# A change to a kernel

A Trainium2 kernel in raw Bass. Each change is traced through the code before it is run; then its result is given, and at the end why.

## The inputs

From the reference program:

~~~python
D_MODEL = 1024
BATCH = 1
SEQ = 512
DEPTH = 2
HEAD_DIM = 64
D_RNN = D_MODEL // 2
H_RNN = D_RNN // HEAD_DIM
RNN_BLOCK = D_RNN // H_RNN
CONV_W = 4
RG_C = 8.0
H_FOX = (D_MODEL // 2) // HEAD_DIM
FOX_W = H_FOX * HEAD_DIM
H_SB = D_MODEL // HEAD_DIM
SB_W = H_SB * HEAD_DIM
D_FF = 11 * D_MODEL // 4
Q_BLOCK = 128
RMS_EPS = 1e-6
N_EVEN = (DEPTH + 1) // 2
N_ODD = DEPTH // 2
HY_IN = 2 * D_RNN + 3 * FOX_W + H_FOX
HY_MIX = D_RNN + FOX_W
DEPTH_2 = 1
GRID_W = 64
CTX_LEN = 256
CHUNK = 128
RET_HEADS = 4
RET_DK = 128
RET_DV = 128
ML_HEADS = 4
ML_DH = 128
RET_W = RET_HEADS * RET_DK
RET_VW = RET_HEADS * RET_DV
ML_W = ML_HEADS * ML_DH
N_ML_GATES = 4 * ML_HEADS
FFN_HIDDEN = -((-8 * D_MODEL) // (3 * 256)) * 256
ROPE_BASE = 10000.0
EPS = 1e-6
IN_WIDTHS = (RET_W, RET_W, RET_VW, RET_VW, ML_W, ML_W, ML_W, ML_W, N_ML_GATES, D_MODEL, D_MODEL)
IN_COLS = sum(IN_WIDTHS)
_drawn_inputs = setup_inputs
def setup_inputs(seed=0):
    out = dict(first_inputs(seed))
    for name, value in second_inputs(seed + 1).items():
        if name != "x":
            out[name + "_2"] = value
    return out
def setup_inputs(seed=0):
    import zlib
    import numpy as np
    out = dict(_drawn_inputs(seed))
    spreads = {}
    factors = {'rg_gate_b': 8.0,
     'fox_qk_norm': 4.487,
     'b_ada_2': 2.796,
     'norm1_gain_2': 7.507,
     'norm2_gain_2': 8.0,
     'final_gain_2': 2.834}
    for name, (base, spread) in spreads.items():
        noise = np.random.default_rng([zlib.crc32(name.encode()), seed]).standard_normal(out[name].shape)
        drawn = base * np.exp(spread * noise) if base else spread * noise
        out[name] = __import__('jax').numpy.asarray(drawn.astype(out[name].dtype))
    for name, factor in factors.items():
        out[name] = (out[name] * factor).astype(out[name].dtype)
    return out
~~~

## The kernel

This version passes the check below. Parts that the changes do not touch are left out, as marked.

~~~python
from contextlib import ExitStack
import numpy as np
import concourse.bass as bass
from concourse import mybir
P = 128
D, S, SC = 1024, 512, 256
KT = D // P
FF = 2816
FT = FF // P
UNIT = 2048
UC = 256
FOXH, SBH, HD = 8, 16, 64
# ... lines 13 to 16 left out
F32, F32R = mybir.dt.float32, mybir.dt.float32r
ALU, ACT, AX = mybir.AluOpType, mybir.ActivationFunctionType, mybir.AxisListType.X
VCOLS = {}
_n = 0
for _name, _k in (("ffn0", 8), ("ffn1", 8), ("ffn2", 8), ("ffn3", 8), ("mix0", 8), ("mix1", 8), ("norm1", 8),
                  ("norm2", 8), ("final", 8), ("b_ada", 48), ("conv_w", 16), ("conv_b", 4), ("gate_b", 8),
                  ("soft", 12), ("qk", 2), ("fox_b", 1), ("ml_b", 2), ("cond", 16)):
    VCOLS[_name] = (_n, _k)
    _n += _k
NVEC = _n
N_ADA, ADA_PER = 24, 8
FFN_IN, FFN_OUT = 22, 12
FFN_UNITS = FFN_IN + FFN_OUT
FFN_CHUNKS = (8, 8, 6)
U_FFN = [0, 49, 83, 133, 209]
U_HY, U_HYO, U_SB, U_SBO, U_B2, U_B2O = 34, 45, 117, 129, 167, 205
N_UNITS = 243
class Tally:
    def __init__(self, sem):
        self.sem, self.n = sem, 0
    def up(self, k=1):
        self.n += k
        return self.sem, k
    def now(self):
        return self.sem, self.n
HY_VISITS = ([("feat", (n, i)) for n in ("u", "q", "k", "gate") for i in range(2)] + [("gates", ("f", 0))]
             + [("tok", ("v", i)) for i in range(2)])
SB_VISITS = [(kind, (n, i)) for i in range(4) for n, kind in (("q", "feat"), ("k", "feat"), ("v", "tok"))]
def sb_halves(h):
    v = 3 * (h // 4) + 3
    return [[(v, 0), (v, 1)], [(v + 1, 0)], [(v + 1, 1), (v + 2, 0)], [(v + 2, 1)]][h % 4] if v < len(SB_VISITS) else []
B2_VISITS = [(kind, (n, i)) for n, kind, k in (
    ("crk", "ctok", 2), ("crv", "ctok", 2), ("cmk", "ctok", 2), ("cmv", "ctok", 2), ("cmg", "cgates", 1),
    ("rk", "feat", 2), ("rq", "feat", 2), ("rv", "tok", 2), ("mg", "gates", 1), ("mk", "feat", 2), ("mv", "tok", 2), ("mq", "feat", 2),
# ... lines 51 to 57 stand in the diff
FFN_NORM = ("ffn0", "ffn1", "ffn2", "ffn3", "norm2")
def build(nc, A):
    ctx = ExitStack()
    with ctx:
        def sb(name, shape, dt=F32):
            return ctx.enter_context(nc.sbuf_tensor("sb_" + name, shape, dt))
        def layout(tag, items):
            with ExitStack() as phase:
                return {n: phase.enter_context(nc.sbuf_tensor(f"{tag}_{n}", s, dt)) for n, s, dt in items}
        def sem(name):
            return ctx.enter_context(nc.semaphore(name))
        PS = ctx.enter_context(nc.psum_tensor("PS", [P, 8, 512], F32))
        XT = sb("XT", [P, KT, S])
        HH, HL = sb("HH", [P, KT, S], F32R), sb("HL", [P, KT, S], F32R)
        RAW = [sb(f"RAW{s}", [P, UNIT]) for s in range(2)]
        WH = [sb(f"WH{s}", [P, UNIT], F32R) for s in range(2)]
        WL = [sb(f"WL{s}", [P, UNIT], F32R) for s in range(2)]
        VEC = sb("VEC", [P, NVEC])
        IDENT, ONES = sb("IDENT", [P, P]), sb("ONES", [P, P])
        EPSC = sb("EPSC", [P, 1])
        SQT, SSACC, RINV = sb("SQT", [P, 2, S]), sb("SSACC", [P, S]), sb("RINV", [P, S])
        HT = sb("HT", [P, 2, S])
        SPT = sb("SPT", [P, 8, 12])
        MOD = sb("MOD", [P, 48, 2])
        CSC = sb("CSC", [P, 3, KT])
        QKG = sb("QKG", [P, 2])
        RCOL = sb("RCOL", [P, TB])
# ... lines 85 to 89 left out
        ff = layout("ff", [("GH", [P, FT, S], F32R), ("GL", [P, FT, S], F32R), ("ADAW", [P, 1024], F32), ("ACC", [P, 2, UC], F32)])
# ... lines 91 to 107 left out
        gr = layout("gr", lead + [("HOLE", [P, 4, S], F32), ("IG", [P, S + SC], F32), ("FG", [P, S + SC], F32)])
        rw = layout("rw", lead + [("QF", [P, 2, S], F32), ("POS", [P, S], F32), ("HOLE", [P, S], F32), ("GATES", [P, 2, S + SC], F32),
                                  ("REL", [P, 896], F32), ("MX", [P, 896], F32), ("SM", [P, TB, S], F32), ("KS", [P, 4, P], F32), ("ST", [P, 2, P], F32)])
        mw = layout("mw", lead + [("MO", [P, 4, S], F32), ("QW", [P, 2, S], F32), ("HOLE", [P, S], F32), ("F", [P, S + SC], F32), ("GM", [P, S + SC], F32),
                                  ("AB", [P, S + SC], F32), ("SEL", [P, 8, P], F32), ("GCOL", [P, 6, 36], F32), ("ONE", [P, S], F32),
                                  ("MSK", [P, 2, P], F32), ("KS", [P, 2, 2, P], F32)])
        ml = layout("ml", lead[:2] + [("W0", [P, TB, S], F32), ("C0", [P, 4, S], F32)] + lead[4:6] + [("W1", [P, TB, S], F32), ("RG", [P, 4, S], F32)])
        po = layout("po", [("MH", [P, KT, S], F32R), ("YH", [P, KT, S], F32R), ("YL", [P, KT, S], F32R), ("ML", [P, KT, S], F32R),
                           ("CT", [P, KT, SC], F32), ("BG", [P, 8, S], F32)])
        def col(name, i=0, n=1, rows=P):
            c = VCOLS[name][0] + i
            return VEC[0:rows, c:c + n]
        def gain_of(name, t):
            return VEC[:, :].rearrange("p (n o) -> p n o", o=1)[:, t + VCOLS[name][0], :]
        def f32(ap):
            return ap.bitcast(F32)
        raw_loaded = [sem(f"raw_loaded{s}") for s in range(2)]
        T = {n: Tally(sem(n)) for n in (
            "vec_in", "small_in", "x_upd", "const_in", "ada_in", "ada_step", "ada_mm", "ada_mod", "mod_ready", "small", "act_step", "dve_step", "pool_step",
            "w_hi", "w_lo", "visit_done", "evac", "sq_ready", "ss_acc", "ss_sum", "rms_ready", "ht_ready", "hh_ready",
            "h_ready", "rcol_mm", "rcol_ready", "a_ready", "silu_ready", "g_scaled", "g_mul", "gelu_ready", "gh_ready", "g_ready", "out_stored",
            "xc_ready", "rg_mm", "rg_sig", "rg_at", "rg_b2", "rg_sq", "y_f32", "y_hi", "y_ready", "up_clear",
            "qk_sq", "qk_ss", "qk_rms", "qk_norm", "f_abs", "f_ln", "c_ready", "c_hi", "c_lo", "fx_const", "sb_const", "sb_sl", "sb_half", "sb_half_out",
            "fx_s", "fx_max", "fx_exp", "fx_p", "fx_t", "fx_pt", "fx_o",
            "sb_z", "sb_ln", "sb_tri", "sb_exp", "sb_o",
            "csq", "css_acc", "css_sum", "crms", "cht", "chh", "ch_ready", "rope_sw", "rope_done",
# ... lines 134 to 140 stand in the diff
        V0 = {"hy": U_HY, "sb": U_SB, "b2": U_B2}
        EV = {"hy": 0, "sb": len(HY_VISITS)}
        EV["b2"] = EV["sb"] + len(SB_VISITS)
        def ev(k):
            return EV["b2"] + 1 + k - sum(kind == "up" for kind, _ in B2_VISITS[:k])
        RES = {"ffn0": 0, "hy": 1, "ffn1": 2, "ffn2": 3, "sb": 4, "ffn3": 5, "b2": 6, "ffn4": 7}
        Y0 = {"hy": 0, "sb": 8, "b2": 16}
        OFF = {0: 0, 1: 512, 3: 896, 2: 1024}
        def zs(h):
            return PS[:, 3 * (h % 2):3 * (h % 2) + 3, :].rearrange("p b c -> p (b c)")
        def PX(h):
            return hy["R"] if h % 2 == 0 else hy["I"]
        def LA(m):
            return SPT[:, 6, m:m + 1]
        def LAN(m):
            return SPT[:, 6, 4 + m:5 + m]
        def SQC(t):
            return SQT[:, t % 2, 0:SC]
        SSC, RINC = HT[:, 0, 0:SC], HT[:, 1, 0:SC]
        DSUM = mw["KS"][:, :, :, :].rearrange("p a b c -> p (a b c)")
        WM = (ml["W0"], ml["W1"])
        def C0N(k):
            return ml["C0"][:, k // 2, 256 * (k % 2):256 * (k % 2) + 256]
        def hy_bank(k):
            return 2 * k if k < 4 else 4 + 2 * (k % 2)
        def bank(k):
            if k < V_RET:
                return 2 * (k % 4)
            if k < V_ML:
                return 4 + 2 * (k % 2)
            if V_UP <= k < V_UP + 4:
                return 2 + 4 * ((k - V_UP) % 2)
            return 6 if k < V_UP else 2 * (k - V_UP - 6)
        def span(d, j):
            return (P * j, S) if d == 0 else (0, P * (j + 1))
        @block.sync
# ... lines 177 to 191 stand in the diff
            sp.wait_ge(*T["out_stored"].now())
        @block.gpsimd
        def _(pool):
            def const(dst, src):
                pool.dma_start(dst, src).then_inc(*T["const_in"].up(16))
            def conditioning(f):
                def half(u, h):
                    pool.dma_start(ADAW[:, :], A["w_ada"][u, :, 1024 * h:1024 * h + 1024]).then_inc(*T["ada_in"].up(16))
                if f:
                    pool.wait_ge(T["ada_step"].sem, 16 * ADA_PER * f)
                half(ADA_PER * f, 0)
                with pool.Fori(0, ADA_PER - 1) as i:
                    pool.wait_ge(T["ada_step"].sem, 16 * i + (16 * ADA_PER * f + 8))
                    half(i + ADA_PER * f, 1)
                    pool.wait_ge(T["ada_step"].sem, 16 * i + (16 * ADA_PER * f + 16))
                    half(i + (ADA_PER * f + 1), 0)
# ... lines 208 to 213 stand in the diff
            const(hy["BD"][:, :, :], A["c_gates"])
            const(hy["B64"][:, :], A["c_b64"])
            const(hy["PT"][:, 1, 2, 0:P], A["c_causal"])
            const(hy["PT"][:, 1, 0:2, :], A["c_sel_fox"])
            pool.wait_ge(T["visit_done"].sem, U_FFN[1])
            conditioning(1)
            conditioning(2)
            pool.wait_ge(T["ada_mod"].sem, N_ADA)
            pool.wait_ge(T["visit_done"].sem, U_SB)
            for n, (name, src) in enumerate((("TRI", "c_tri"), ("NONE", "c_negones"), ("MASK", "c_strict"))):
                const(sbm["W"][:, 0, P * n:P * n + P], A[src])
            pool.wait_ge(T["visit_done"].sem, U_FFN[3] + 1)
            const(b2["CT"][:, :, :], A["ctx"])
            pool.wait_ge(T["visit_done"].sem, U_B2)
            const(b2["ROPE"][:, :, :], A["c_rope"])
            pool.wait_ge(T["rope_done"].sem, 8)
            pool.wait_ge(T["visit_done"].sem, U_B2 + V_RET)
            const(rw["REL"][:, :], A["c_rel"])
            const(rw["POS"][:, :], A["c_pos"])
            pool.wait_ge(T["rt_out"].sem, 4)
            const(mw["SEL"][:, :, :], A["c_sel_ml"])
            const(mw["MSK"][:, :, :], A["c_msk_ml"])
        @block.scalar
        def _(act):
            st, sm = T["act_step"], T["small"]
            def split_hi(slot, free):
                if free is not None:
                    act.wait_ge(T["visit_done"].sem, free)
# ... lines 242 to 247 stand in the diff
                u = base + off
                free = per * i + (base + off - 1)
                act.wait_ge(raw_loaded[u % 2], per * 8 * i + 16 * (u // 2 + 1))
                split_hi(u % 2, free if not isinstance(free, int) or free > 0 else None)
            def logs_table():
                act.preload_act_table_set("natural_log_exp_and_others")
            def root_inverse(dst, src, width):
                act.activation(dst, src, ACT.Ln, scale=1.0 / width, bias=EPSC[:, 0:1]).then_inc(*st.up())
                act.wait_ge(*st.now())
                return act.activation(dst, dst, ACT.Exp, scale=-0.5)
            def inverse(m):
                logs_table()
                act.wait_ge(T["ss_sum"].sem, m + 1)
                root_inverse(RINV[:, :], PS[:, 4, :], D).then_inc(*T["rms_ready"].up())
            def high_x(name, t):
                act.activation(HH[:, t, :], XT[:, t, :], ACT.Copy, scale=gain_of(name, t)).then_inc(*T["hh_ready"].up())
            def norm(m, shift=None):
                inverse(m)
                if m != N_NORM["final"]:
                    high_parts(m, shift, 0, KT)
            def high_parts(m, shift, k0, k1):
                for kt in range(k0, k1):
                    act.wait_ge(T["ht_ready"].sem, 8 * (m - N_LATE) + kt + 1)
                    if shift is None:
                        ins = act.activation(HH[:, kt, :], HT[:, kt % 2, :], ACT.Copy)
                    else:
                        ins = act.activation(HH[:, kt, :], HT[:, kt % 2, :], ACT.Identity, bias=shift(kt))
                    ins.then_inc(*T["hh_ready"].up())
            def ffn(n, shift=None, lead=None, tail=None, aside=None):
# ... lines 277 to 301 left out
                with act.Fori(1, FFN_IN // 2) as i:
# ... lines 303 to 307 left out
            def residual(r, u0, chunks, loop, then=None, aside=None):
                def group(i, j):
                    for c in range(chunks):
                        if not (isinstance(i, int) and u0 + chunks * (2 * i + j) + c + 1 >= N_UNITS):
# ... lines 312 to 320 left out
                if loop:
                    with act.Fori(0, 2) as i:
# ... lines 323 to 328 left out
            def feat(dst, i, b, func=ACT.Copy, scale=1.0):
                for m in range(2):
                    last = act.activation(dst[:, 2 * i + m, :], PS[:, b + m, :], func, scale=scale)
                return last
            def tok(dst, i, b, blocks=TB, scale=1.0):
                for t in range(0, blocks, 2):
                    last = act.activation(dst[:, t:t + 2, UC * i:UC * i + UC],
                                          PS[:, b + t // 2, :].rearrange("p (t c) -> p t c", t=2), ACT.Copy, scale=scale)
                return last
            act.dma_start(VEC[:, :], A["vec"]).then_inc(*T["vec_in"].up(16))
            for dst, name in ((IDENT, "c_ident"), (ONES, "c_ones"), (CEX, "c_cex")):
                act.dma_start(dst[:, :], A[name]).then_inc(*T["small_in"].up(16))
            act.wait_ge(T["vec_in"].sem, 16)
            act.activation(CS[:, :], col("cond", 0, 16), ACT.Silu).then_inc(*T["cond_ready"].up())
# ... lines 343 to 361 left out
            def gate(g, dst):
                for m in range(4):
                    act.wait_ge(T["rg_mm"].sem, 4 * g + m + 1)
                    act.activation(dst[:, m, :], PS[:, m, :], ACT.Sigmoid, bias=col("gate_b", 4 * g + m)).then_inc(*T["rg_sig"].up())
            def squares(t0):
                act.wait_ge(T["evac"].sem, 4 if t0 < 4 else 6)
                for t in (t0, t0 + 1):
                    src = (hy["Q"] if t < 4 else hy["K"])[:, t % 4, :]
                    if t >= 2:
                        act.wait_ge(T["qk_ss"].sem, t - 1)
                    act.activation(SQT[:, t % 2, :], src, ACT.Square).then_inc(*T["qk_sq"].up())
# ... lines 373 to 457 left out
            for n, name in enumerate(("TRI", "NONE", "MASK")):
# ... lines 459 to 506 left out
                if c == 1:
                    logs_table()
                    act.wait_ge(T["css_sum"].sem, 1)
                    root_inverse(RINC, PS[:, 0, 0:SC], D).then_inc(*T["crms"].up())
                if c == 10:
                    for t in range(KT):
                        act.wait_ge(T["cht"].sem, t + 1)
                        if t == 0:
                            act.wait_ge(T["visit_done"].sem, U_FFN[3] + FFN_IN + 10)
                        act.activation(hc["HCH"][:, t, :], SQC(t), ACT.Identity, bias=MOD[:, t, 1:2]).then_inc(*T["chh"].up())
                    act.wait_ge(T["ch_ready"].sem, KT)
            ffn(3, tail=context_squares, aside=context)
            rots = [0]
            def prepare(k):
                split(U_B2 + k + 1)
            def take(k):
                (name, i), b = B2_VISITS[k][1], bank(k)
                act.wait_ge(T["visit_done"].sem, U_B2 + k + 1)
                if name in ("rq", "rk"):
                    scale = P ** -0.5 if name == "rk" else 1.0
                    for m in range(2):
                        if rots[0]:
                            act.wait_ge(T["rope_done"].sem, rots[0])
                        act.activation(b2[name.upper()][:, 2 * i + m, :], PS[:, b + m, :], ACT.Copy, scale=scale)
                        act.activation(b2["SW"][0:64, 0, :], PS[64:128, b + m, :], ACT.Copy, scale=scale)
                        last = act.activation(b2["SW"][64:128, 0, :], PS[0:64, b + m, :], ACT.Copy, scale=scale)
                        rots[0] += 1
# ... lines 534 to 539 stand in the diff
                elif name == "rg":
                    last = feat(ml["RG"], i, b, ACT.Silu)
                elif name == "mo":
                    last = feat(mw["MO"], i, b, ACT.Sigmoid)
                elif name in ("br", "bm"):
                    last = feat(po["BG"], i % 2 + (2 if name == "bm" else 0), b, ACT.Sigmoid)
                else:
                    kind, scale = B2_VISITS[k][0], P ** -0.5 if name in ("crk", "mk", "cmk") else 1.0
                    if kind == "feat":
                        last = feat(b2[name.upper()], i, b, scale=scale)
                    else:
                        last = tok(b2[name.upper()], i, b, TB if kind == "tok" else 2, scale)
                last.then_inc(*T["evac"].up())
            prepare(0)
            inverse(N_NORM["norm1"])
            for k in range(V_RET):
                take(k)
                prepare(k + 1)
                if k < 4:
                    high_parts(N_NORM["norm1"], lambda kt: MOD[:, kt, 0:1], 2 * k, 2 * k + 2)
            def retained(h):
                act.wait_ge(T["rt_o"].sem, h + 1)
                act.activation(b2["RQ"][:, h, :], PS[:, 3, :], ACT.Copy).then_inc(*T["rt_out"].up())
            for h in range(NH):
                act.wait_ge(T["rt_e"].sem, h + 1)
                act.activation(rw["MX"][:, :], rw["MX"][:, :], ACT.Exp).then_inc(*T["rt_x"].up())
                if h:
# ... lines 567 to 598 left out
            def weights(k):
# ... lines 600 to 615 left out
            weights(0)
            take(V_PREP + 2)
            prepare(V_PREP + 3)
            weights(1)
            for h in range(NH):
                if h + 1 < NH:
                    weights(2 * h + 2)
                take(V_ML + h)
                prepare(V_ML + h + 1)
                if h + 1 < NH:
                    weights(2 * h + 3)
# ... lines 627 to 648 left out
            for i in range(2):
# ... lines 650 to 655 left out
                for m in range(4):
                    act.wait_ge(T["up_m"].sem, 4 * i + m + 1)
                    act.activation(po["MH"][:, 4 * i + m, :], SQT[:, m % 2, :], ACT.Copy).then_inc(*T["up_hi"].up())
# ... lines 659 to 664 left out
        def _(dve):
            st, sm = T["dve_step"], T["small"]
            def split_lo(slot, u):
                dve.wait_ge(T["w_hi"].sem, u + 1)
                dve.tensor_tensor(WL[slot][:, :], RAW[slot][:, :], f32(WH[slot][:, :]), ALU.subtract).then_inc(*T["w_lo"].up())
            def split(u):
                if u < N_UNITS:
# ... lines 672 to 681 left out
            def norm(m, gain, shift=None):
                dve.wait_ge(T["rms_ready"].sem, m + 1)
                final = m == N_NORM["final"]
                def scaled(kt):
                    dst = XT[:, kt, :] if final else HT[:, kt % 2, :]
                    if kt >= 2 and not final:
                        dve.wait_ge(T["h_ready"].sem, 8 * m + kt - 1)
                    dve.scalar_tensor_tensor(dst, XT[:, kt, :], gain(kt), RINV[:, :], ALU.mult, ALU.mult).then_inc(*T["ht_ready"].up())
# ... lines 690 to 705 left out
            def sum_square(count, slot):
                dve.wait_ge(T["sq_ready"].sem, count + 1)
                dve.wait_ge(T["ss_acc"].sem, count)
                dve.tensor_tensor(SSACC[:, :], SSACC[:, :], SQT[:, slot, :], ALU.add).then_inc(*T["ss_acc"].up())
# ... lines 710 to 713 left out
            def over_rms(dst, i, b, t0, blocks):
                for t in range(blocks):
                    last = dve.tensor_scalar(dst[:, t0 + t, UC * i:UC * i + UC], PS[:, b + t // 2, UC * (t % 2):UC * (t % 2) + UC],
                                             RCOL[:, t0 + t:t0 + t + 1], None, ALU.mult)
                return last
            def conditioning(u, h):
                dve.wait_ge(T["ada_in"].sem, 32 * u + 16 * h + 16)
                for k in range(4 * h, 4 * h + 4):
                    for j in range(2):
                        w, c = ADAW[:, UC * (k % 4):UC * (k % 4) + UC], CS[:, 2 * k + j:2 * k + j + 1]
# ... lines 724 to 736 left out
            def ffn(n, gain=None, shift=None, scale=0.5, lead=None, tail=None, aside=None):
# ... lines 738 to 783 left out
                with dve.Fori(1, ADA_PER) as i:
# ... lines 785 to 787 left out
                with dve.Fori(ADA_PER, FFN_IN // 2) as i:
# ... lines 789 to 793 left out
            def residual(r, u0, chunks, loop, scale, then=None, aside=None):
                dve.memset(SSACC[:, :], 0.0).then_inc(*st.up())
                cleared = st.n
                def group(i, j):
                    for c in range(chunks):
                        if not (isinstance(i, int) and u0 + chunks * (2 * i + j) + c + 1 >= N_UNITS):
# ... lines 800 to 812 left out
                if loop:
                    with dve.Fori(0, 2) as i:
# ... lines 815 to 822 left out
            dve.wait_ge(T["vec_in"].sem, 16)
            Z = col("soft", 0, 12)
            a, e, u, l, d, t, la, sp = (SPT[:, k, :] for k in range(8))
            dve.scalar_tensor_tensor(a, Z, -1.0, Z, ALU.mult, ALU.max).then_inc(*sm.up())
            for t_ in range(KT):
                low_x(N_NORM["ffn0"], "ffn0", t_)
                if t_ == 1:
                    split(0)
            def start_sums():
                for t_ in range(KT):
                    sum_square(t_, t_ % 2)
                dve.wait_ge(T["small_in"].sem, 48)
                dve.wait_ge(T["cond_ready"].sem, 1)
                dve.wait_ge(sm.sem, 2)
                sm.n = 2
                dve.tensor_scalar(u, e, 1.0, None, ALU.add).then_inc(*sm.up())
                dve.wait_ge(sm.sem, 4)
                step(dve.tensor_scalar(d, u, -1.0, 1e-7, ALU.add, ALU.max))
                step(dve.reciprocal(d, d))
                step(dve.tensor_tensor(l, l, e, ALU.mult))
                step(dve.tensor_tensor(l, l, d, ALU.mult))
                step(dve.scalar_tensor_tensor(t, u, 1.0, e, ALU.is_equal, ALU.mult))
                step(dve.tensor_tensor(l, l, t, ALU.add))
                step(dve.tensor_scalar(t, Z, -1.0, 0.0, ALU.mult, ALU.max))
                step(dve.tensor_tensor(sp, t, l, ALU.add))
                step(dve.tensor_scalar(SPT[:, 6, 0:4], SPT[:, 7, 0:4], -8.0, None, ALU.mult))
                step(dve.tensor_scalar(SPT[:, 6, 4:8], SPT[:, 7, 0:4], 8.0, None, ALU.mult))
                step(dve.tensor_scalar(LGS[:, 0:8], SPT[:, 7, 4:12], -1.0, None, ALU.mult))
                step(dve.tensor_copy(LGS[:, 8:16], SPT[:, 7, 4:12]))
                step(dve.tensor_scalar(LGS[:, 16:20], SPT[:, 7, 8:12], -(S + 1.0), None, ALU.mult))
                step(dve.tensor_scalar(QKG[:, 0:1], col("qk", 0), HD ** -0.5, None, ALU.mult))
                step(dve.tensor_copy(QKG[:, 1:2], col("qk", 1)))
            ffn(0, lead=start_sums)
            XC, R, I, UP = hy["XC"], hy["R"], hy["I"], hy["UP"]
            F1, F2, F0, C = hy["PT"][0:8, 0, 0, :], hy["PT"][0:8, 0, 1, :], hy["PT"][0:8, 0, 2, :], hy["PT"][:, 0, 3, :]
            def prepare(k):
                split(U_HY + k + 1)
            def convolve(m):
                taps = [UP[:, m, 1 + j:1 + j + S] for j in range(4)]
                step(dve.tensor_scalar(XC[:, m, :], taps[0], col("conv_w", m), col("conv_b", m), ALU.mult, ALU.add))
                for j in range(1, 4):
                    ins = dve.scalar_tensor_tensor(XC[:, m, :], taps[j], col("conv_w", 4 * j + m), XC[:, m, :], ALU.mult, ALU.add)
                    if j < 3:
                        step(ins)
                ins.then_inc(*T["xc_ready"].up())
            def gain(m):
                dve.wait_ge(T["rg_at"].sem, m + 1)
                if m:
                    dve.wait_ge(*T["rg_b2"].now())
                step(dve.tensor_tensor(HT[:, 0, :], UP[:, m, 0:S], UP[:, m, 0:S], ALU.mult))
                dve.scalar_tensor_tensor(R[:, m, :], HT[:, 0, :], 1.0, R[:, m, :], ALU.add, ALU.mult).then_inc(*T["rg_b2"].up())
            def recur(m):
                dve.wait_ge(T["rg_sq"].sem, m + 1)
                step(dve.tensor_tensor(I[:, m, :], I[:, m, :], R[:, m, :], ALU.mult))
                step(dve.tensor_tensor_scan(XC[:, m, :], UP[:, m, 0:S], I[:, m, :], 0.0, ALU.mult, ALU.add))
                dve.tensor_tensor(XC[:, m, :], XC[:, m, :], hy["GT"][:, m, :], ALU.mult).then_inc(*T["y_f32"].up())
            def normed(t):
                dst = (hy["Q"] if t < 4 else hy["K"])[:, t % 4, :]
                dve.wait_ge(T["qk_rms"].sem, t + 1)
                dve.scalar_tensor_tensor(dst, dst, QKG[:, t // 4:t // 4 + 1], HT[:, t % 2, :], ALU.mult, ALU.mult).then_inc(*T["qk_norm"].up())
            def take(k):
# ... lines 884 to 889 left out
                else:
                    dst, o = (UP, 4) if name == "u" else (hy["GT" if name == "gate" else name.upper()], 0)
                    for m in range(2):
                        last = dve.tensor_tensor(dst[:, 2 * i + m, o:S + o], PS[:, b + m, :], RINV[:, :], ALU.mult)
# ... lines 894 to 942 left out
            step(dve.tensor_scalar(F0, F0, col("fox_b", rows=8), None, ALU.add))
# ... lines 944 to 972 left out
            def out_low(y, hi, lo, src):
                dve.wait_ge(T["y_hi"].sem, y)
                dve.tensor_tensor(lo, src, f32(hi), ALU.subtract).then_inc(*T["y_ready"].up())
# ... lines 976 to 985 left out
            for j in range(2):
                step(dve.tensor_tensor(MOD[:, :, j], MOD[:, :, j], col("b_ada", 0, 48), ALU.add))
            for k, (g, lo, j) in enumerate((("norm1", 8, 0), ("norm1", 8, 1), ("norm2", 32, 0))):
                ins = dve.scalar_tensor_tensor(CSC[:, k, :], MOD[:, lo:lo + 8, j], 1.0, col(g, 0, 8), ALU.add, ALU.mult)
# ... lines 990 to 1059 left out
            def prepare(k):
                split(U_B2 + k + 1)
            prepare(0)
            normed = norm(N_NORM["norm1"], lambda kt: CSC[:, 0, kt:kt + 1], lambda kt: MOD[:, kt, 0:1])
            for k in range(V_RET):
                name, i = B2_VISITS[k][1]
                if name in ("rq", "rk"):
                    dve.wait_ge(T["const_in"].sem, 16 * 9)
                    for m in range(2):
                        q = b2[name.upper()][:, 2 * i + m, :]
                        if m == 0:
                            dve.wait_ge(T["rope_sw"].sem, T["rot_in"].n + 1)
                            T["rot_in"].n += 1
# ... lines 1073 to 1113 left out
            def both_scans(dst, src, op):
                for rows, c, x, end in ((slice(0, 4), (lambda t: t[0:4, 0:SC]), (lambda t: t[0:4, SC:SC + S]), dst[0:4, SC - 1:SC]),
                                        (slice(32, 36), (lambda t: t[32:36, 0:SC][:, ::-1]), (lambda t: t[32:36, SC:SC + S][:, ::-1]), dst[32:36, 0:1])):
                    step(dve.tensor_tensor_scan(c(dst), ONE[rows, 0:SC], c(src), 0.0, ALU.mult, op))
                    step(dve.tensor_tensor_scan(x(dst), ONE[rows, 0:S], x(src), end, ALU.mult, op))
# ... lines 1119 to 1138 left out
            def key_sums(k):
# ... lines 1140 to 1145 left out
                for n, j in enumerate(order):
# ... lines 1147 to 1220 left out
            for i in range(2):
# ... lines 1222 to 1227 left out
                def products_ret(m):
                    t = 4 * i + m
                    if t >= 2:
                        dve.wait_ge(T["m_ready"].sem, t - 1)
                    dve.wait_ge(T["visit_done"].sem, U_B2 + k + 5)
                    dve.tensor_tensor(HT[:, m % 2, :], PS[:, 4 + m, :], po["BG"][:, m, :], ALU.mult).then_inc(*T["up_c"].up())
                def products_ml(m):
                    dve.wait_ge(T["visit_done"].sem, U_B2 + k + 6)
                    dve.tensor_tensor(SQT[:, m % 2, :], PS[:, m, :], po["BG"][:, 4 + m, :], ALU.mult).then_inc(*T["up_c"].up())
                def merged(m):
                    dve.wait_ge(T["up_c"].sem, 8 * i + (4 if m < 2 else 2 * m + 2))
                    dve.tensor_tensor(SQT[:, m % 2, :], HT[:, m % 2, :], SQT[:, m % 2, :], ALU.add).then_inc(*T["up_m"].up())
                def low(m):
                    dve.wait_ge(T["up_hi"].sem, 4 * i + m + 1)
                    dve.tensor_tensor(po["ML"][:, 4 * i + m, :], SQT[:, m % 2, :], f32(po["MH"][:, 4 * i + m, :]), ALU.subtract)\
                        .then_inc(*T["m_ready"].up())
# ... lines 1244 to 1259 left out
            norm(N_NORM["final"], lambda kt: col("final", kt))(0, KT)
        @block.tensor
        def _(pe):
# ... lines 1263 to 1268 left out
            def feature_major(slot, xh, xl, banks, tokens=S, k0=0, n=KT, start=True, stop=True, width=UC, ready=None, by=None, m0=0,
                              w0=0):
                wh, wl = (w[slot][:, :].rearrange("p (k c) -> p k c", c=width) for w in (WH, WL))
                for k in range(n):
                    if ready is not None:
                        pe.wait_ge(by or T["h_ready"].sem, ready + k + 1)
                    for m, b in enumerate(banks):
# ... lines 1276 to 1279 left out
            def token_major(slot, xh, xl, b, blocks, t0=0):
                wh, wl = (w[slot][:, :].rearrange("p (k c) -> p k c", c=UC) for w in (WH, WL))
                for t in range(blocks):
                    out = PS[:, b + t // 2, UC * (t % 2):UC * (t % 2) + UC]
# ... lines 1284 to 1294 left out
            def ffn(n, aside=None):
# ... lines 1296 to 1309 left out
                def pair(i, first, carry):
                    for s, banks in ((0, (0, 1)), (1, (2, 3))):
                        pe.wait_ge(T["w_lo"].sem, 2 * i + (u0 + s + 1))
# ... lines 1313 to 1321 left out
                with pe.Fori(1, ADA_PER) as i:
                    pair(i, False, carries)
                with pe.Fori(ADA_PER, FFN_IN // 2) as i:
                    pair(i, False, False)
                residual(RES[f"ffn{n}"], u0 + FFN_IN, FFN_CHUNKS, GH, GL, n < 3, 22 * n, aside=aside)
            def residual(r, u0, chunks, xh, xl, loop, g0=None, tiles=None, aside=None):
                def group(i, j):
                    for c, n in enumerate(chunks):
                        u = u0 + len(chunks) * j + c
                        pe.wait_ge(T["w_lo"].sem, 2 * len(chunks) * i + (u + 1))
# ... lines 1332 to 1340 left out
                if loop:
                    with pe.Fori(0, 2) as i:
# ... lines 1343 to 1348 left out
            def project(u, kind, b, ready=None):
                pe.wait_ge(T["w_lo"].sem, u + 1)
                if kind in ("feat", "gates"):
                    last = feature_major(u % 2, HH, HL, (b,) if kind == "gates" else (b, b + 1), ready=ready)
# ... lines 1353 to 1365 left out
            def gates(g):
# ... lines 1367 to 1384 left out
            gates(0)
            visit(5)
            gates(1)
# ... lines 1388 to 1449 left out
            def half(k, s):
                u = U_SB + k
                if s == 0:
                    pe.wait_ge(T["w_lo"].sem, u + 1)
# ... lines 1454 to 1473 left out
            def sb_logs(h):
                pe.wait_ge(T["sb_sl"].sem, h + 1)
                for i in range(TB):
                    for j in range(i, TB):
                        w = S - P * j
                        o = OFF[i] + P * (j - i)
                        for part in ("SH", "SL"):
                            last = pe.matmul(zs(h)[:, o:o + w], sbm["TRI" if i == j else "NONE"][:, :], sbm[part][:, h % 2, OFF[j]:OFF[j] + w],
# ... lines 1482 to 1510 left out
            def visit(k):
                if k >= V_UP + 4:
                    pe.wait_ge(T["up_m"].sem, 2 if k == V_UP + 6 else 4)
# ... lines 1514 to 1522 left out
                project(U_B2 + k, B2_VISITS[k][0], bank(k), 8 * N_NORM["norm1"] if k == V_CTX else None)
# ... lines 1524 to 1572 left out
            for k in range(2 * NH):
                pe.wait_ge(T["ml_ks"].sem, k + 1)
                for part in range(2):
                    for b in range(2):
                        v = b2["CMV"][:, b, P * (k // 2):P * (k // 2) + P] if part == 0 else ONES[:, :]
                        o = 256 * (k % 2) + P * part
# ... lines 1579 to 1589 left out
            def ml_values(k):
# ... lines 1591 to 1600 left out
                for n, j in enumerate(order):
# ... lines 1602 to 1605 left out
            def part(v, m, k0, k1):
                u = U_B2 + v
                if k0 + m == 0:
                    pe.wait_ge(T["evac"].sem, ev(v - (1 if v >= V_ML else 2)))
                    pe.wait_ge(T["w_lo"].sem, u + 1)
                return feature_major(u % 2, HH, HL, (6 + m,), k0=k0, n=k1 - k0, w0=k0, m0=m, start=k0 == 0, stop=k1 == KT)
            part(V_PREP + 2, 0, 0, KT)
            pe.wait_ge(T["ml_c0c"].sem, NH)
            spread(0)
            part(V_PREP + 2, 1, 0, KT).then_inc(*T["visit_done"].up())
# ... lines 1616 to 1618 left out
            for h in range(NH):
                spread(2 * h + 1)
                part(V_ML + h, 0, 0, KT)
                part(V_ML + h, 1, 0, 3)
                ml_scores(h, 2)
                ml_scores(h, 3)
                part(V_ML + h, 1, 3, 6)
# ... lines 1626 to 1630 left out
                part(V_ML + h, 1, 6, KT).then_inc(*T["visit_done"].up())
# ... lines 1632 to 1643 left out
            for i in range(2):
# ... lines 1645 to 1648 left out
                for s in range(2):
                    u = U_B2 + V_UP + 6 * i + 4 + s
                    pe.wait_ge(T["w_lo"].sem, u + 1)
# ... lines 1652 to 1658 left out
            pe.wait_ge(T["up_m"].sem, 6)
            residual(RES["b2"], U_B2O, (8,), po["MH"], po["ML"], False, tiles=T["m_ready"].sem)
            ffn(4)
            norm(N_NORM["final"])
def _tiles(w, cols):
    w = np.asarray(w)[:, cols]
    return w.reshape(w.shape[0] // P, P, w.shape[1]).transpose(1, 0, 2)
def _unit(w, cols):
    t = _tiles(w, cols)
    out = np.zeros((P, UNIT // UC, UC) if t.shape[2] <= UC else (P, UNIT // t.shape[2], t.shape[2]), np.float32)
    out[:, :t.shape[1], :t.shape[2]] = t
    return out.reshape(P, UNIT)
def _ffn_units(w_in, w_out):
    units = []
    for i in range(FT // 2):
        units += [_unit(w_in, slice(UC * i, UC * i + UC)), _unit(w_in, slice(FF + UC * i, FF + UC * i + UC))]
    for j in range(D // UC):
        at = 0
        for n in FFN_CHUNKS:
            units.append(_unit(w_out[at:at + P * n], slice(UC * j, UC * j + UC)))
            at += P * n
    return units
def _columns(w, lo, n):
    return [_unit(w, slice(lo + UC * i, lo + UC * i + UC)) for i in range(n // UC)]
def _placed(w, places):
    t = np.zeros((w.shape[0], UC), np.float32)
    for p, c in places:
        t[:, p] = w[:, c]
    return _unit(t, slice(0, UC))
def _col(v):
    return np.asarray(v).reshape(-1, P).T
def _constants():
    f = np.float32
    r = np.arange(P)
    t = np.arange(S)
    row, colm = (t // 64).astype(f), (t % 64).astype(f)
    inv = (10000.0 ** (-np.arange(32, dtype=np.float64) / 32)).astype(f)
    ang = np.concatenate([row[:, None] * inv, colm[:, None] * inv], -1).T.astype(np.float64)
    rope = np.stack([np.concatenate([np.cos(ang), np.cos(ang)]), np.concatenate([-np.sin(ang), np.sin(ang)])], 1)
    sel_fox = np.zeros((P, 8, P))
    for h in range(8):
        sel_fox[h, h] = -1
    sel_ml = np.zeros((P, 8, P))
    for k in range(8):
        sel_ml[32 * (k % 2) + k // 2, k] = -1
    s = np.arange(P)[:, None]
    cex = np.stack([255 - r, 127 - r, r, 128 + r], 1)
    return {k: np.ascontiguousarray(v, dtype=f) for k, v in {
        "c_ident": np.eye(P), "c_ones": np.ones((P, P)), "c_cex": cex,
        "c_b64": np.kron(np.eye(2), np.ones((64, 64))), "c_causal": np.where(r[None, :] <= s, 0.0, NEG), "c_sel_fox": sel_fox.reshape(P, 2, 512),
        "c_tri": np.where(s >= r[None, :], -1.0, 0.0), "c_negones": -np.ones((P, P)),
        "c_strict": np.where(s < r[None, :], 0.0, NEG), "c_rope": rope,
        "c_rel": (np.arange(896) - 384)[None, :] - s, "c_pos": np.broadcast_to(t + 1.0, (P, S)),
        "c_sel_ml": sel_ml, "c_msk_ml": np.stack([np.where(r[None, :] >= s, 0.0, NEG), np.where(r[None, :] <= s, 0.0, NEG)], 1),
    }.items()}
def _pack(a):
    g = {k: np.asarray(v) for k, v in a.items()}
    hy, b2, out = g["hy_w_in"][0], g["w_in_2"][0], {}
    out["w_ada"] = np.stack(_columns(g["w_ada_2"][0], 0, 6 * D))
    ffn = [_ffn_units(g["ffn_w_in"][l, k], g["ffn_w_out"][l, k]) for l in range(2) for k in range(2)]
    units = ffn[0] + _columns(hy, 0, 512) + _columns(hy, D, D) + _columns(hy, 512, 512)
    units += [_placed(hy, [(h, 2560 + h) for h in range(8)])] + _columns(hy, 2 * D, 512) + _columns(g["hy_w_out"][0], 0, D)
# ... lines 1721 to 1729 stand in the diff
    units += _columns(g["w_out_2"][0], 0, D) + _ffn_units(g["w_ffn_in_2"][0], g["w_ffn_out_2"][0])
    assert len(units) == N_UNITS
    out["weights"] = np.stack(units)
    vec = np.zeros((P, NVEC), np.float32)
    def put(name, v):
        c, n = VCOLS[name]
        assert v.shape[1] == n
        vec[0:v.shape[0], c:c + n] = v
    for l in range(2):
        for k in range(2):
            put(f"ffn{2 * l + k}", _col(g["ffn_norm"][l, k]))
        put(f"mix{l}", _col(g["mix_norm"][l]))
    put("norm1", _col(g["norm1_gain_2"][0]))
    put("norm2", _col(g["norm2_gain_2"][0]))
    put("final", _col(g["final_gain_2"]))
    put("b_ada", _col(g["b_ada_2"][0]))
    put("conv_w", _col(g["rg_conv_w"][0]))
    put("conv_b", _col(g["rg_conv_b"][0]))
    put("gate_b", _col(g["rg_gate_b"][0]))
# ... lines 1749 to 1757 stand in the diff
    gw = g["rg_gate_w"][0]
    bd = np.zeros((P, 8, P), np.float32)
    for k in range(2):
        for m in range(4):
            for q in range(2):
                bd[64 * q:64 * q + 64, 4 * k + m, 64 * q:64 * q + 64] = gw[k, 2 * m + q]
    out["c_gates"] = bd
    out["x"] = _tiles(g["x"][0].T, slice(0, S))
    out["ctx"] = _tiles(g["ctx_2"][0].T, slice(0, SC))
    out.update(_constants())
    return {k: np.ascontiguousarray(v) for k, v in out.items()}
def kernel(**inputs):
    import concourse.bacc as _bacc
    from concourse.bass_utils import run_bass_kernel_spmd as _run
    nc = _bacc.Bacc("TRN2", target_bir_lowering=False, num_devices=1)
    arrays, A = {}, {}
    for name, a in _pack(inputs).items():
        arrays["in_" + name] = a
        A[name] = nc.dram_tensor("in_" + name, a.shape, F32, kind="ExternalInput").ap()
    A["out"] = nc.dram_tensor("out_t", (P, KT, S), F32, kind="ExternalOutput").ap()
    build(nc, A)
    got = _run(nc, [arrays], core_ids=[0]).results[0]["out_t"]
    return np.ascontiguousarray(got.transpose(2, 1, 0).reshape(1, S, D))
~~~

## The check

Each version is built for the chip and then run in the instruction-level simulator with its race detector on. The run must end, and the outputs must be finite and agree with the reference within bounds. A version can fail by a data race, a semaphore race, a deadlock, NaN or inf, wrong values, a read of memory that it has not written, or a refusal by the build. The simulator fills memory that was never written with NaN and refuses most reads of bytes that still belong to an earlier tile. The race detector takes semaphore waits and drains, with what follows from them, as order. Queue order serves between TensorE's matmuls and transposes, except in the row-tile case below; on another engine it does not order a compute instruction's write after an earlier compute instruction's read, whatever the distance. It also counts as data races, when nothing orders them, two engines on one PSUM bank and 32-partition quadrant, reads included; two matmuls from different row tiles of one tiling mode into one bank and quadrant; and two Pool instructions in which different Q7 cores both read or both write the same 16 partitions, the cores being counted from each operand's start partition. A wait on an engine's compute instruction covers its earlier compute instructions. Most reads of SBUF or PSUM bytes last written under another tensor's name are refused, padding included.

## Change 1, to the kernel above

~~~diff
--- before.py
+++ after.py
@@ -51,7 +51,9 @@
     ("rg", "feat", 2), ("mo", "feat", 2)) for i in range(k)]
 V_CTX, V_RET, V_PREP, V_ML = 9, 15, 19, 22
 UP_VISITS = [v for h in range(2) for v in [("feat", (n, i)) for n in ("br", "bm") for i in range(2)] + [("up", (n, h)) for n in ("ret", "ml")]]
+B2_UNITS = [6, 7, 8, 9, 10, 11, 12, 13, 14, 0, 1, 4, 5, 2, 3, 15]
 V_UP = len(B2_VISITS)
+GATE_UNITS = [U_B2 + k for k, v in enumerate(B2_VISITS) if "gates" in v[0]]
 B2_VISITS = B2_VISITS + UP_VISITS
 N_NORM = {"ffn0": 0, "mix0": 1, "ffn1": 2, "ffn2": 3, "mix1": 4, "ffn3": 5, "norm1": 6, "norm2": 7, "final": 8}
 N_LATE = 6
@@ -134,7 +136,7 @@
             "rt_e", "rt_x", "rt_m", "rt_qx", "rt_q", "rt_ce", "rt_ks", "rt_st", "rt_stc", "rt_s", "rt_sm", "rt_o", "rt_out",
             "ml_abs", "ml_ln", "ml_rows", "ml_gt", "ml_gc", "ml_gcp", "ml_ws", "ml_ks", "ml_c0", "ml_c0c", "ml_s", "ml_g",
             "ml_w", "ml_diag", "ml_qw", "ml_sm", "ml_num", "ml_den", "ml_den_in", "ml_den_read", "ml_h", "hn_in", "hn_sq", "hn_ss", "hn_rms",
-            "up_c", "up_m", "up_hi", "m_ready", "rot_in")}
+            "up_c", "up_m", "up_hi", "m_ready", "rot_in", "mlb_in", "gates_in")}
         X0 = 16
         T["cond_ready"] = Tally(sem("cond_ready"))
         block = ctx.enter_context(nc.Block())
@@ -177,15 +179,27 @@
         def _(sp):
             def load(slot, unit):
                 sp.dma_start(RAW[slot][:, :], A["weights"][unit]).then_inc(raw_loaded[slot], 16)
+            def load_gates(slot, unit):
+                dst, src = (t.rearrange("p (k c) -> p k c", c=UC) for t in (RAW[slot][:, :], A["weights"][unit]))
+                sp.dma_start(dst[:, :, 0:64], src[:, :, 0:64]).then_inc(*T["gates_in"].up(16))
+                sp.dma_start(dst[:, :, 64:P], src[:, :, P:P + 64]).then_inc(raw_loaded[slot], 16)
             sp.dma_start(XT[:, :, :], A["x"]).then_inc(*T["x_upd"].up(16))
             load(0, 0)
             load(1, 1)
-            with sp.Fori(0, (N_UNITS - 2) // 2) as i:
+            with sp.Fori(0, (U_B2 - 3) // 2) as i:
                 for s in range(2):
                     sp.wait_ge(T["w_lo"].sem, 2 * i + s + 1)
                     load(s, 2 * i + s + 2)
-            sp.wait_ge(T["w_lo"].sem, N_UNITS - 2)
-            load((N_UNITS - 1) % 2, N_UNITS - 1)
+            sp.wait_ge(T["w_lo"].sem, U_B2 - 2)
+            load((U_B2 - 1) % 2, U_B2 - 1)
+            for k, unit in enumerate(B2_UNITS):
+                sp.wait_ge(T["w_lo"].sem, U_B2 + k - 1)
+                (load_gates if "gates" in B2_VISITS[k][0] else load)((U_B2 + k) % 2, U_B2 + unit)
+            u1 = U_B2 + len(B2_UNITS)
+            with sp.Fori(0, (N_UNITS - u1) // 2) as i:
+                for s in range(2):
+                    sp.wait_ge(T["w_lo"].sem, 2 * i + (u1 + s - 1))
+                    load((u1 + s) % 2, 2 * i + (u1 + s))
             for t in range(0, KT, 2):
                 sp.wait_ge(T["ht_ready"].sem, 8 * (N_NORM["final"] - N_LATE) + t + 2)
                 sp.dma_start(A["out"][:, t:t + 2, :], XT[:, t:t + 2, :]).then_inc(*T["out_stored"].up(16))
@@ -208,6 +222,8 @@
                 pool.wait_ge(T["ada_step"].sem, 16 * ADA_PER * (f + 1) - 8)
                 half(ADA_PER * (f + 1) - 1, 1)
             conditioning(0)
+            pool.wait_ge(T["vec_in"].sem, 16)
+            pool.dma_start(col("ml_b", 1, rows=100)[64:100, :], A["vec"][0:36, VCOLS["ml_b"][0] + 1:VCOLS["ml_b"][0] + 2]).then_inc(*T["mlb_in"].up(16))
             pool.wait_ge(T["ada_mod"].sem, ADA_PER)
             pool.wait_ge(T["visit_done"].sem, U_HY)
             pool.memset(hy["UP"][:, :, 0:4], 0.0).then_inc(*T["up_clear"].up())
@@ -242,6 +258,8 @@
                 act.activation(WH[slot][:, :], RAW[slot][:, :], ACT.Copy).then_inc(*T["w_hi"].up())
             def split(u):
                 if u < N_UNITS:
+                    if u in GATE_UNITS:
+                        act.wait_ge(T["gates_in"].sem, 16 * GATE_UNITS.index(u) + 16)
                     act.wait_ge(raw_loaded[u % 2], 16 * (u // 2 + 1))
                     split_hi(u % 2, u - 1 if u >= 2 else None)
             def split_at(base, per, i, off):
@@ -534,6 +552,7 @@
                         if m == 0:
                             last.then_inc(*T["rope_sw"].up())
                 elif name in ("cmg", "mg"):
+                    act.wait_ge(T["mlb_in"].sem, 16)
                     lo, w = (0, SC) if name == "cmg" else (SC, S)
                     act.activation(gr["IG"][0:36, lo:lo + w], PS[0:36, b, 0:w], ACT.Identity, bias=col("ml_b", 0, rows=36))
                     last = act.activation(gr["FG"][0:36, lo:lo + w], PS[64:100, b, 0:w], ACT.Identity, bias=col("ml_b", 1, rows=100)[64:100, :])
@@ -1721,9 +1740,9 @@
     units += ffn[1] + ffn[2] + [_unit(g["sb_w_qkv"][0], slice(D * n + UC * i, D * n + UC * i + UC)) for i in range(4) for n in range(3)] + _columns(g["sb_w_out"][0], 0, D) + ffn[3]
     part = lambda i: _columns(b2, 512 * i, 512)
     gates = [(32 * d + h, 4096 + 8 * d + h) for d in range(2) for h in range(4)]
-    gates += [(64 + 32 * d + h, 4096 + 8 * d + 4 + h) for d in range(2) for h in range(4)]
+    gates += [(P + 32 * d + h, 4096 + 8 * d + 4 + h) for d in range(2) for h in range(4)]
     gates = [_placed(b2, gates)]
-    units += part(1) + part(2) + part(5) + part(6) + gates + part(1) + part(0) + part(2) + gates + part(5) + part(6) + part(4) + part(3) + part(7)
+    units += part(1) + part(2) + part(0) + part(1) + part(2) + part(5) + part(6) + gates + gates + part(5) + part(6) + part(4) + part(3) + part(7)
     for i in range(2):
         units += _columns(b2, 4112 + 512 * i, 512) + _columns(b2, 4112 + D + 512 * i, 512)
         units += [_unit(g[n][0], slice(512 * i, 512 * i + 512)) for n in ("w_ret_up_2", "w_ml_up_2")]
@@ -1749,9 +1768,9 @@
     put("soft", np.concatenate([_col(g["rg_lambda"][0]), np.broadcast_to(g["ret_decay_logit_2"][0].reshape(1, 8), (P, 8))], 1))
     put("qk", np.concatenate([g["fox_qk_norm"][0]] * 2, 1).T)
     put("fox_b", g["fox_fgate_b"][0][:, None])
-    mb, b = g["mlstm_gate_bias_2"][0], np.zeros((100, 2), np.float32)
+    mb, b = g["mlstm_gate_bias_2"][0], np.zeros((36, 2), np.float32)
     for d in range(2):
-        b[32 * d:32 * d + 4, 0], b[64 + 32 * d:68 + 32 * d, 1] = mb[2 * d], mb[2 * d + 1]
+        b[32 * d:32 * d + 4, 0], b[32 * d:32 * d + 4, 1] = mb[2 * d], mb[2 * d + 1]
     put("ml_b", b)
     put("cond", np.stack([_col(g["c_2"][0]), _col(g["c_ctx_2"])], 2).reshape(P, 16))
     out["vec"] = vec
~~~

### Trace

1. Hunks in order.
- Globals: `B2_UNITS` (16 entries) maps a visit to a DRAM unit; `GATE_UNITS` lists the visits whose kind contains "gates".
- Tallies: two new semaphores, `mlb_in` and `gates_in`.
- SP: `load_gates` makes two partial DMAs into a `RAW` slot; the weight loop is cut into a loop, a tail, 16 static loads and a second loop.
- Pool: one DMA from `A["vec"]` into `VEC` rows 64:100, one column.
- ScalarE `split`: an extra wait on `gates_in`.
- ScalarE `take`: an extra wait on `mlb_in`.
- `_pack`: gate columns move from 64+ to 128+; the b2 units are reordered.
- `_pack`: the `ml_b` bias has 36 rows instead of 100.

2. Does `B2_UNITS` undo the reorder? The visits are crk 0-1, crv 2-3, cmk 4-5, cmv 6-7, cmg 8, rk 9-10, rq 11-12, rv 13-14, mg 15, mk 16-17. This agrees with `V_CTX, V_RET, V_PREP, V_ML = 9, 15, 19, 22`. The new DRAM order is part1 at 0-1, part2 at 2-3, part0 at 4-5, part1 at 6-7, part2 at 8-9, part5 at 10-11, part6 at 12-13, gates at 14 and 15, then part5 at 16. Through the map, visits 0-1 take 6,7 (part1), 2-3 take 8,9 (part2), 4-5 take 10,11 (part5), 6-7 take 12,13 (part6), and 8 takes 14 (gates). Visits 9-10 take 0,1 (part1), 11-12 take 4,5 (part0), 13-14 take 2,3 (part2), and 15 takes 15 (gates). The old list gave part1, part2, part5, part6, gates, part1, part0, part2, gates: identical visit by visit. The total is 7*2+2+10 = 26 units as before, so the assert on `N_UNITS` holds.

3. SP loop counts, with `U_B2` = 167. `Fori(0, 82)` loads units 2 to 165: trip 0 waits `w_lo` 1 then 2 and loads 2, 3; trip 40 waits 81, 82 and loads 82, 83; trip 81 waits 163, 164 and loads 164, 165. The tail waits 165, so unit 164 is split, and loads 166 into slot 0. Static k=0 waits 166, so unit 165 has left slot 1, and fills slot 167%2 = 1. k=15 waits 181 and fills slot 0 for sequence number 182. With `u1` = 183, the last loop has 30 trips: i=0 waits 182 and 183 and fills slots 1, 0 with 183, 184; i=29 loads 241 and 242. All 243 sequence numbers are covered once, in alternating slots.

4. Does `raw_loaded` keep its count? In `load_gates` only the second DMA increments it, by 16; the first goes to `gates_in`. Thus each unit still adds 16, and `act.wait_ge(raw_loaded[u % 2], 16 * (u // 2 + 1))` meets the same numbers: unit 175 is slot 1, 16*88; unit 182 is slot 0, 16*92. The two DMAs are on separate semaphores, so the hazard the Trainium skill's DMA page describes, of one semaphore shared by two DMAs in flight, does not apply.

5. Is the first gate DMA always waited on before the split? `GATE_UNITS` is built before `UP_VISITS` is appended, giving k=8 and 15: units 175 and 182. "gates" in "cgates" is true, and SP uses the same test, so both agree. ScalarE reaches unit 175 through `prepare(7)` and 182 through `prepare(14)`, both in the `for k in range(V_RET)` loop, which runs `prepare(1)` to `prepare(15)`. Each calls `split` with a plain integer. The waits are 16 and 32. The second gate load is issued after `w_lo` 181, long after unit 175 was split, so no increment of it can meet the first wait.

6. Could VectorE read `RAW` before the first gate DMA lands? `dve.wait_ge(T["w_hi"].sem, u + 1)` precedes the subtraction, and `w_hi` comes from the ScalarE copy that follows both waits. For the reverse direction, SP waits `w_lo` of the unit two back; that VectorE subtraction itself waited for the ScalarE copy, so both readers of the slot are finished.

7. What stands in columns 128:256 of each k block, which `load_gates` leaves alone? The slot's previous unit, 173 or 180, filled all 2048 columns under the same name. So the full-slot copy to `WH` and the subtraction to `WL` read finite, written data, neither NaN nor foreign. For the token gates, `project` passes `(b,)` alone, so one output of 128 columns is formed, m=0. The cgates branch and the matmul's slice are in omitted lines; the printed consumer reads only `PS[0:36, b, ...]` and `PS[64:100, b, ...]`, which come from columns 0:128.

8. Column placement. Input gates sit at 0-3 and 32-35 of the source. Forget gates sit at 128-131 and 160-163. `dst[:, :, 64:P]` takes `src[:, :, P:P + 64]`, so 128 goes to 64 and 160 to 96. The result is rows 64-67 and 96-99, exactly the old layout, and the rest of the copied columns are the zeros of `_placed`. Source and destination shapes are both [128, 8, 64], with last dim contiguous, as the DMA page advises, and partitions in dim 0, which it requires of the SBUF side.

9. The bias. `_pack` now puts rows 0-3 and 32-35 of column 1. The Pool DMA copies vec rows 0:36 to `VEC` rows 64:100, so 0-3 become 64-67 and 32-35 become 96-99. Shapes are [36, 1] both sides. Both dtypes are fp32, so there is no cast. Column 0 is unchanged for rows 0-35, and `col("ml_b", 0, rows=36)` reads just those.

10. Is that write ordered against the load of all of `VEC`? `pool.wait_ge(T["vec_in"].sem, 16)` stands before it, with `vec_in` raised by the single ScalarE DMA; so the write after write is ordered. Readers: the column is number 164 (`ml_b` at 163). Its neighbours `fox_b` and `cond` are separate columns, and `gain_of` selects single gain columns below 72. The one printed reader of these bytes is the FG activation, which follows `act.wait_ge(T["mlb_in"].sem, 16)`; the value never exceeds 16, and both visits may test it. Earlier values in rows 64:100 are zeros that no printed line uses.

11. Can a new wait block for ever? The Pool DMA follows `conditioning(0)`, which must in any case finish before the Pool memset of `UP`; the `vec_in` load depends on nothing. The DMA that raises `gates_in` is issued by SP before the second half of the same unit on the same queue. SP needs only `w_lo` of earlier units, which do not depend on the gate visit itself. No cycle appears.

12. Build limits: the printed tally list plus two stays under the 256 semaphores on the core, of which some are reserved. No SBUF is added. `load_gates` gives 128*8/16 = 64 runs per engine, far below 65,535.

13. Weighing. No printed line yields a fault. The riskiest access is the full-slot read of `RAW` at units 175 and 182, fed by two DMAs; it is closed by `act.wait_ge(T["gates_in"].sem, 16 * GATE_UNITS.index(u) + 16)` next to the `raw_loaded` wait. The remaining doubt is the unseen cgates branch and any builder view of the 4-byte-run DMA. The forecast is that the version passes.

Verdict before the run: it passes the check (chance of passing: 90 in 100).

### Result

The version was refused by the build.

~~~text
ValueError: Your last dimension for in_vec ap.ap=[[181, 36]] isn't contiguous! This results in O(n) DMAs for 1 element each. Fix or silence with `dma_start(..., allow_slow_non_contiguous=True)` or `with nc.allow_non_contiguous_dma(reason=...)`, which add [1, 1] padding
  line 1797, in kernel: build(nc, A)
  line 207, in build: @block.gpsimd
  line 226, in _: pool.dma_start(col("ml_b", 1, rows=100)[64:100, :], A["vec"][0:36, VCOLS["ml_b"][0] + 1:VCOLS["ml_b"][0] + 2]).then_inc(*T["mlb_in"].up(16))
~~~

## Trying a fix

The builder refuses the Pool DMA at line 226. Its source takes rows 0:36 and one column of `A["vec"]`, whose rows are `NVEC` = 181 elements long. The one-element column leaves `[[181, 36]]`: 36 elements, each 181 apart, with no contiguous run as last dimension. The new `pool.dma_start(col("ml_b", 1, rows=100)[64:100, :], ...)` line sets it off; step 9 compared only shapes and dtypes. A repair can move the forget bias in contiguous runs, still into rows 64:100. `ml_b` holds two adjacent columns, 163 and 164, so copying both gives a last dimension of two elements at step 1. It needs neither another input nor a permission flag. The added column 163 in rows 64:100 is used by neither bias operand. `load_gates` does not share the slip: its runs are 64 elements.

~~~diff
--- before.py
+++ after.py
@@ -224,5 +224,5 @@
             conditioning(0)
             pool.wait_ge(T["vec_in"].sem, 16)
-            pool.dma_start(col("ml_b", 1, rows=100)[64:100, :], A["vec"][0:36, VCOLS["ml_b"][0] + 1:VCOLS["ml_b"][0] + 2]).then_inc(*T["mlb_in"].up(16))
+            pool.dma_start(col("ml_b", 0, 2, rows=100)[64:100, :], A["vec"][0:36, VCOLS["ml_b"][0]:VCOLS["ml_b"][0] + 2]).then_inc(*T["mlb_in"].up(16))
             pool.wait_ge(T["ada_mod"].sem, ADA_PER)
             pool.wait_ge(T["visit_done"].sem, U_HY)
~~~

Both sides are now [36, 2] with step 1 in the last dimension, so the refusal should go. The write covers columns 163 and 164 of rows 64:100, after `vec_in`; the input bias is read only in rows 0:36, and the forget bias waits for `mlb_in`. Counts and space stay the same. The remaining risk is a fault that the early refusal hid, chiefly in the partial gate loads or the left-out `cgates` branch. Chance of passing: 88 in 100.

The patched version passed the check.

The run confirms that the two-column source is accepted and that nothing hidden behind the refusal fails the check; the patched version was not run on a chip. The patch cures the fault and keeps the whole change, at the price of copying an unused column. The try's "step 9 compared only shapes and dtypes" is false: that step also traced rows, "0-3 become 64-67 and 32-35 become 96-99".

## Why change 1 failed

The rule is the message's: in a raw Bass kernel such as this one, the builder refuses a DMA whose source's last dimension is not contiguous, unless that is allowed explicitly. The Trainium skill's DMA page supports the reason: a strided last dimension lowers to one descriptor per element. Before the change, `_pack` wrote the forget bias straight into rows 64-67 and 96-99 of `vec`, and it arrived with the one DMA of all of `VEC`; no DMA took a single column for it.

On a chip. The build refuses this version, so no program exists and nothing reaches a chip.

The trace in hindsight. Step 9 stopped short. It checked, rightly, that both sides are [36, 1] and fp32 and that the rows fall in place, and closed there. It never wrote the source out as step and count, though step 8 had asked for "last dim contiguous" of the gate DMAs. Step 12, on build limits, counted the runs of `load_gates` and passed over the bias DMA. Step 13's "No printed line yields a fault" is false: the bias DMA is a printed line. The step named "any builder view of the 4-byte-run DMA" as a doubt, but did not follow it.

The printed code was enough to see the stride: `vec` is `np.zeros((P, NVEC), np.float32)`, so a slice one column wide has no step but the row's. The DMA page's row on a strided or non-contiguous last dim was the cue to ask whether the builder accepts it.

Steps 2 to 4, recounted, hold. Step 11's reasoning on the Pool queue was written for a DMA that the build refused, but it carries over to the patched version, whose DMA stands at the same place with the same waits; that version ran to its end.

To carry over. When a change to a raw Bass kernel adds a DMA from DRAM, such as one that reads a single column of a wider tensor, write its source as step and count after size-1 dimensions are dropped: a last step above 1 is refused by this builder unless the non-contiguous form is allowed explicitly.
